# A change to a kernel

A Trainium2 kernel in Tile. Each change is traced through the code before it is run; then its result is given, and at the end why.

## The inputs

From the reference program:

~~~python
D_MODEL = 1024
BATCH = 1
SEQ = 1024
DEPTH = 1
ATTN_HEADS = 8
HEAD_DIM = 64
ATTN_WIDTH = ATTN_HEADS * HEAD_DIM
CONV_WIDTH = D_MODEL - ATTN_WIDTH
CONV_KERNEL = 31
D_FF = 2816
FFN_KERNEL = 3
BLOCK_Q = 128
IN_WIDTH = 3 * ATTN_WIDTH + 2 * CONV_WIDTH
EPS = 1e-6
kernel_name = "hybrid_stickbreak_conformer_convffn"
_drawn_inputs = setup_inputs
def setup_inputs(seed: int = 0) -> dict:
    key = jax.random.key(seed)
    ks = jax.random.split(key, 16)
    f32 = jnp.float32
    out_scale = (2.0 * DEPTH) ** -0.5
    def nrm(k, shape, s):
        return jax.random.normal(k, shape, f32) * s
    return {
        "x": jax.random.normal(ks[0], (BATCH, SEQ, D_MODEL), f32),
        "norm1_g": 1.0 + nrm(ks[1], (DEPTH, D_MODEL), 0.02),
        "w_in": nrm(ks[2], (DEPTH, D_MODEL, IN_WIDTH), D_MODEL ** -0.5),
        "q_norm_g": 1.0 + nrm(ks[3], (DEPTH, HEAD_DIM), 0.02),
        "k_norm_g": 1.0 + nrm(ks[4], (DEPTH, HEAD_DIM), 0.02),
        "conv_dw_w": nrm(ks[5], (DEPTH, CONV_KERNEL, CONV_WIDTH), CONV_KERNEL ** -0.5),
        "conv_dw_b": nrm(ks[6], (DEPTH, CONV_WIDTH), 0.01),
        "conv_ln_g": 1.0 + nrm(ks[7], (DEPTH, CONV_WIDTH), 0.02),
        "conv_ln_b": nrm(ks[8], (DEPTH, CONV_WIDTH), 0.01),
        "w_out": nrm(ks[9], (DEPTH, D_MODEL, D_MODEL), D_MODEL ** -0.5 * out_scale),
        "norm2_g": 1.0 + nrm(ks[10], (DEPTH, D_MODEL), 0.02),
        "w_up": nrm(ks[11], (DEPTH, D_MODEL, 2 * D_FF), D_MODEL ** -0.5),
        "ffn_dw_w": nrm(ks[12], (DEPTH, FFN_KERNEL, D_FF), FFN_KERNEL ** -0.5),
        "ffn_dw_b": nrm(ks[13], (DEPTH, D_FF), 0.01),
        "w_down": nrm(ks[14], (DEPTH, D_FF, D_MODEL), D_FF ** -0.5 * out_scale),
    }
def setup_inputs(seed=0):
    import zlib
    import numpy as np
    out = dict(_drawn_inputs(seed))
    spreads = {}
    factors = {'norm1_g': 5.309,
     'q_norm_g': 8.0,
     'k_norm_g': 8.0,
     'conv_dw_b': 8.0,
     'conv_ln_g': 22.666,
     'conv_ln_b': 46.503,
     'norm2_g': 5.506,
     'ffn_dw_b': 32.201}
    for name, (base, spread) in spreads.items():
        noise = np.random.default_rng([zlib.crc32(name.encode()), seed]).standard_normal(out[name].shape)
        drawn = base * np.exp(spread * noise) if base else spread * noise
        out[name] = __import__('jax').numpy.asarray(drawn.astype(out[name].dtype))
    for name, factor in factors.items():
        out[name] = (out[name] * factor).astype(out[name].dtype)
    return out
~~~

## The kernel

This version passes the check below.

~~~python
from contextlib import ExitStack, contextmanager
import concourse.bass as bass
import concourse.tile as tile
from concourse import mybir
from concourse._compat import with_exitstack
from concourse.masks import make_identity
F32 = mybir.dt.float32
F32R = mybir.dt.float32r
BF16 = mybir.dt.bfloat16
AF = mybir.ActivationFunctionType
ALU = mybir.AluOpType
AX = mybir.AxisListType
PSUM = bass.MemoryType.PSUM
P = 128
S = 1024
D = 1024
NT = S // P
ND = D // P
H = 8
DH = 64
CW = 512
KC = 31
DFF = 2816
NF = DFF // P
KF = 3
EPS = 1e-6
BIG = 1e30
CHUNKS = [3, 3, 3, 3, 3, 3, 2, 2]
LATE = 1 << 20
@with_exitstack
def kernel_body(
    ctx: ExitStack,
    tc: tile.TileContext,
    x: bass.AP,
    norm1_g: bass.AP,
    w_in: bass.AP,
    q_norm_g: bass.AP,
    k_norm_g: bass.AP,
    conv_dw_w: bass.AP,
    conv_dw_b: bass.AP,
    conv_ln_g: bass.AP,
    conv_ln_b: bass.AP,
    w_out: bass.AP,
    norm2_g: bass.AP,
    w_up: bass.AP,
    ffn_dw_w: bass.AP,
    ffn_dw_b: bass.AP,
    w_down: bass.AP,
    out: bass.AP,
):
    nc = tc.nc
    x, out = x[0], out[0]
    w_in, w_out, w_up, w_down = w_in[0], w_out[0], w_up[0], w_down[0]
    x_t = x.rearrange("(t p) d -> t p d", p=P)
    out_t = out.rearrange("(t p) d -> t p d", p=P)
    w_in_k = w_in.rearrange("(k p) n -> p k n", p=P)
    w_up_k = w_up.rearrange("(k p) n -> p k n", p=P)
    ctx.enter_context(nc.allow_low_precision("float32r operands are exact splits of float32"))
    ctx.enter_context(nc.allow_non_contiguous_dma("per-channel parameters"))
    def f32(ap):
        return ap.bitcast(F32)
    @contextmanager
    def late(offset=LATE):
        tc.cur_priority += offset
        yield
        tc.cur_priority -= offset
    cst = ctx.enter_context(tc.tile_pool(name="cst", bufs=1))
    psz = ctx.enter_context(tc.tile_pool(name="psz", bufs=2, space=PSUM))
    pss = ctx.enter_context(tc.tile_pool(name="pss", bufs=2, space=PSUM))
    pso = ctx.enter_context(tc.tile_pool(name="pso", bufs=2, space=PSUM))
    dram = ctx.enter_context(tc.tile_pool(name="dram", bufs=1, space=bass.MemoryType.DRAM))
    x_part = [dram.tile([P, D], F32, tag=f"xp{t}", name=f"x_part{t}") for t in range(NT)]
    def const(shape, dt, name):
        return cst.tile(shape, dt, tag=name, name=name)
    ident = const([P, P], F32, "ident")
    make_identity(nc, ident)
    ident_b = const([P, P], BF16, "ident_b")
    nc.vector.tensor_copy(ident_b, ident)
    zero_b = const([P, P], BF16, "zero_b")
    nc.vector.memset(zero_b, 0.0)
    mask_b = const([P, P], BF16, "mask_b")
    nc.gpsimd.affine_select(mask_b, zero_b, pattern=[[-1, P]], base=0, channel_multiplier=1,
                            compare_op=ALU.is_gt, fill=-BIG)
    expo = const([P, 16], F32, "expo")
    nc.vector.memset(expo, -0.5)
    cols_a = const([P, P], F32, "cols_a")
    cols_b = const([P, P], F32, "cols_b")
    NC = CW // P
    sizes = [("q", 1), ("k", 1), ("cb", NC), ("lg", NC), ("lb", NC), ("fb", NF), ("fw", KF * NF)]
    at, n_rows = {}, 0
    for name, size in sizes:
        at[name] = n_rows
        n_rows += size
    def load_params():
        rows = wp.tile([P, 2, P], F32, tag="raw", name="rows", bufs=2)
        rows_a, rows_b = rows[:, 0, :], rows[:, 1, :]
        for name, src in (("cb", conv_dw_b), ("lg", conv_ln_g), ("lb", conv_ln_b), ("fb", ffn_dw_b)):
            n = src.shape[1] // P
            nc.gpsimd.dma_start(rows_a[at[name]:at[name] + n, :], src[0].rearrange("(r p) -> r p", p=P))
        for name, src in (("q", q_norm_g), ("k", k_norm_g)):
            for j in range(2):
                nc.gpsimd.dma_start(rows_a[at[name]:at[name] + 1, j * DH:(j + 1) * DH], src)
        nc.gpsimd.dma_start(rows_a[at["fw"]:at["fw"] + KF * NF, :], ffn_dw_w[0].rearrange("j (f p) -> (j f) p", p=P))
        nc.gpsimd.dma_start(rows_b[:KC * NC, :], conv_dw_w[0].rearrange("j (c p) -> (j c) p", p=P))
        for rows, cols, n in ((rows_a, cols_a, n_rows), (rows_b, cols_b, KC * NC)):
            pt = pso.tile([P, 512], F32, tag="s", name="params")
            nc.tensor.transpose(pt[:, :n], rows[:n, :], ident[:n, :n])
            nc.vector.tensor_copy(cols[:, :n], pt[:, :n])
    def par(name, i):
        return cols_a[:, at[name] + i:at[name] + i + 1]
    def tap(c, j):
        return cols_b[:, j * NC + c:j * NC + c + 1]
    def rstd(dst, sums, scale):
        nc.gpsimd.tensor_scalar(dst, sums, scale, EPS, op0=ALU.mult, op1=ALU.add)
        nc.gpsimd.tensor_tensor(dst, dst, expo[:, :dst.shape[-1]], op=ALU.pow)
    def split(hi, lo, src):
        nc.scalar.copy(hi, src)
        nc.vector.tensor_tensor(lo, src, f32(hi), op=ALU.subtract)
    def mm3(ps, a_hi, a_lo, b_hi, b_lo, first, last):
        nc.tensor.matmul(ps, a_hi, b_hi, start=first, stop=False)
        nc.tensor.matmul(ps, a_hi, b_lo, start=False, stop=False)
        nc.tensor.matmul(ps, a_lo, b_hi, start=False, stop=last)
    small = ctx.enter_context(tc.tile_pool(name="small", bufs=4))
    mix_ctx = ExitStack()
    mixp = mix_ctx.enter_context(tc.tile_pool(name="mixp", bufs=1))
    mixed = mixp.tile([P, ND, S], F32, tag="mixed", name="mixed")
    qkv_ctx = ExitStack()
    qkvp = qkv_ctx.enter_context(tc.tile_pool(name="qkvp", bufs=6, reuse_waits="tile"))
    in_ctx = ExitStack()
    hp = in_ctx.enter_context(tc.tile_pool(name="hp", bufs=1, side="right", reuse_waits="tile"))
    wp = in_ctx.enter_context(tc.tile_pool(name="wp", bufs=2, side="right", reuse_waits="tile"))
    cp = in_ctx.enter_context(tc.tile_pool(name="cp", bufs=1, side="right", reuse_waits="tile"))
    h_hi = hp.tile([P, ND, S], F32R, tag="hh", name="h_hi")
    h_lo = hp.tile([P, ND, S], F32R, tag="hl", name="h_lo")
    g1 = mixed[:, 0, :]
    nc.scalar.dma_start(g1, norm1_g.to_broadcast([P, D]))
    def transposed(hi, lo, src, t):
        for i in range(2):
            pt = pss.tile([P, 4, P], F32, tag="s", name=f"hT{t}_{i}")
            for k in range(4):
                nc.tensor.transpose(pt[:, k, :], src[:, (4 * i + k) * P:(4 * i + k + 1) * P], ident)
            where = (slice(None), slice(4 * i, 4 * i + 4), slice(t * P, (t + 1) * P))
            split(hi[where], lo[where], pt)
    load_params()
    qgain = const([P, 1], F32, "qgain")
    nc.vector.tensor_scalar(qgain, par("q", 0), par("k", 0), DH ** -0.5, op0=ALU.mult, op1=ALU.mult)
    xs = [qkvp.tile([P, 2, D], F32, tag="qkv", name=f"x{j}") for j in range(NT // 2)]
    def norm_in(t):
        xt = xs[t // 2][:, t % 2, :]
        nc.sync.dma_start(xt, x_t[t])
        sq = small.tile([P, 1], F32, tag="sq", name=f"sq{t}")
        rs = small.tile([P, 1], F32, tag="rs", name=f"rs{t}")
        nc.scalar.activation(mixed[:, 1 + t % 3, :], xt, AF.Square, accum_out=sq)
        rstd(rs, sq, 1.0 / D)
        nc.vector.scalar_tensor_tensor(xt, xt, rs, g1, op0=ALU.mult, op1=ALU.mult)
        transposed(h_hi, h_lo, xt, t)
    def load_w(pool, src, shape, name, hi_tag="whl", bufs=8, raw_bufs=2):
        raw = pool.tile([P] + shape, F32, tag="raw", name=f"raw_{name}", bufs=raw_bufs)
        nc.sync.dma_start(raw, src)
        hi = pool.tile([P] + shape, F32R, tag=hi_tag, name=f"hi_{name}", bufs=bufs)
        lo = pool.tile([P] + shape, F32R, tag=hi_tag, name=f"lo_{name}", bufs=bufs)
        split(hi, lo, raw)
        return hi, lo
    qkv = {}
    def project(part, blk, before=None):
        col = {"q": 0, "k": 512, "v": 1024}[part] + blk * 256
        ws = [load_w(wp, w_in_k[:, 4 * i:4 * i + 4, col:col + 256], [4, 256], f"{part}{blk}_{i}") for i in range(2)]
        dst = qkvp.tile([P, NT, 256], F32, tag="qkv", name=f"{part}{blk}")
        qkv[part, blk] = dst
        for half in range(2):
            ps = psz.tile([P, 4, 256], F32, tag="z", name=f"{part}{blk}_{half}")
            for i in range(4):
                t = 4 * half + i
                if before:
                    before(t)
                tok = slice(t * P, (t + 1) * P)
                for k in range(ND):
                    hi, lo = ws[k // 4]
                    mm3(ps[:, i, :], h_hi[:, k, tok], h_lo[:, k, tok], hi[:, k % 4, :], lo[:, k % 4, :],
                        k == 0, k == ND - 1)
            d = dst[:, 4 * half:4 * half + 4, :]
            if part == "v":
                nc.scalar.copy(d, ps)
                continue
            sq = small.tile([P, 16], F32, tag="sq", name=f"sq_{part}{blk}_{half}")
            rs = small.tile([P, 16], F32, tag="rs", name=f"rs_{part}{blk}_{half}")
            dh = d.rearrange("p t (h d) -> p (t h) d", d=DH)
            ph = ps.rearrange("p t (h d) -> p (t h) d", d=DH)
            for i in range(16):
                nc.scalar.activation(dh[:, i, :], ph[:, i, :], AF.Square, accum_out=sq[:, i:i + 1])
            rstd(rs, sq, 1.0 / DH)
            for i in range(16):
                nc.scalar.activation(dh[:, i, :], ph[:, i, :], AF.Copy, scale=rs[:, i:i + 1])
    project("v", 0, before=norm_in)
    for c in range(CW // P):
        cpad = cp.tile([P, KC - 1 + S], F32, tag="cpad", name=f"cpad{c}", bufs=4)
        nc.vector.memset(cpad[:, :KC - 1], 0.0)
        body = cpad[:, KC - 1:]
        for part, base in (("b", 3 * 512 + CW), ("a", 3 * 512)):
            col = base + c * P
            hi, lo = load_w(wp, w_in_k[:, :, col:col + P], [ND, P], f"glu_{part}{c}")
            for n in range(2):
                cols = slice(n * 512, (n + 1) * 512)
                ps = (pss, pso)[n].tile([P, 512], F32, tag="s", name=f"glu_{part}{c}_{n}")
                for k in range(ND):
                    mm3(ps, hi[:, k, :], lo[:, k, :], h_hi[:, k, cols], h_lo[:, k, cols], k == 0, k == ND - 1)
                if part == "b":
                    nc.scalar.activation(body[:, cols], ps, AF.Sigmoid)
                else:
                    nc.vector.tensor_tensor(body[:, cols], ps, body[:, cols], op=ALU.mult)
        acc = mixed[:, 4 + c, :]
        with late():
            nc.vector.tensor_scalar(acc, cpad[:, 0:S], tap(c, 0), par("cb", c), op0=ALU.mult, op1=ALU.add)
            for j in range(1, KC):
                nc.vector.scalar_tensor_tensor(acc, cpad[:, j:j + S], tap(c, j), acc,
                                               op0=ALU.mult, op1=ALU.add)
    for part, blk in (("k", 0), ("q", 0), ("k", 1), ("q", 1), ("v", 1)):
        project(part, blk)
    in_ctx.close()
    at_ctx = ExitStack()
    ap_ = at_ctx.enter_context(tc.tile_pool(name="attn", bufs=2, side="right", reuse_waits="tile"))
    wo = at_ctx.enter_context(tc.tile_pool(name="wo", bufs=1, side="right", reuse_waits="tile"))
    def load_wo(wo, k0):
        ws = []
        for k in range(4):
            raw = wo.tile([P, D], F32, tag="raw", name=f"rawo{k0 + k}")
            nc.sync.dma_start(raw, w_out[(k0 + k) * P:(k0 + k + 1) * P, :])
            hi = wo.tile([P, D], F32R, tag=f"hi{k}", name=f"hio{k0 + k}")
            lo = wo.tile([P, D], F32R, tag=f"lo{k}", name=f"loo{k0 + k}")
            split(hi, lo, raw)
            ws.append((hi, lo))
        return ws
    def conv_norm():
        for n in range(2):
            ys = []
            for i in range(4):
                t = 4 * n + i
                pt = pss.tile([P, 512], F32, tag="s", name=f"ln{t}")
                for c in range(4):
                    nc.tensor.transpose(pt[:, c * P:(c + 1) * P], mixed[:, 4 + c, t * P:(t + 1) * P], ident)
                st = small.tile([P, 6], F32, tag="st", name=f"st{t}")
                mv = small.tile([P, 2], F32, tag="mv", name=f"mv{t}")
                rs = small.tile([P, 1], F32, tag="lr", name=f"lr{t}")
                nc.vector.bn_stats(st, pt)
                nc.vector.bn_aggr(mv, st)
                rstd(rs, mv[:, 1:2], 1.0)
                if i % 2 == 0:
                    ys.append(ap_.tile([P, 2, 512], F32, tag="xt", name=f"y{t}"))
                nc.vector.tensor_scalar(ys[-1][:, i % 2, :], pt, mv[:, 0:1], rs, op0=ALU.subtract, op1=ALU.mult)
            for c in range(4):
                pt = pso.tile([P, 512], F32, tag="s", name=f"lnT{n}_{c}")
                for i in range(4):
                    nc.tensor.transpose(pt[:, i * P:(i + 1) * P], ys[i // 2][:, i % 2, c * P:(c + 1) * P], ident)
                dst = mixed[:, 4 + c, n * 512:(n + 1) * 512]
                sg = ap_.tile([P, 512], F32, tag="mh", name=f"sg{n}_{c}")
                nc.scalar.activation(sg, pt, AF.Sigmoid, scale=par("lg", c), bias=par("lb", c))
                nc.scalar.activation(dst, pt, AF.Identity, scale=par("lg", c), bias=par("lb", c))
                nc.vector.tensor_tensor(dst, dst, sg, op=ALU.mult)
    def out_proj(pool, t, k0, ws, add):
        tok = slice(t * P, (t + 1) * P)
        hi = pool.tile([P, 4, P], F32R, tag="mh", name=f"mh{k0}_{t}", bufs=2)
        lo = pool.tile([P, 4, P], F32R, tag="ml", name=f"ml{k0}_{t}", bufs=2)
        split(hi, lo, mixed[:, k0:k0 + 4, tok])
        for n in range(2):
            cols = slice(n * 512, (n + 1) * 512)
            ps = pso.tile([P, 512], F32, tag="s", name=f"op{k0}_{t}_{n}")
            for k in range(4):
                mm3(ps, hi[:, k, :], lo[:, k, :], ws[k][0][:, cols], ws[k][1][:, cols], k == 0, k == 3)
            add(cols, ps)
    def out_proj_conv(t, ws):
        xt = ap_.tile([P, D], F32, tag="xt", name=f"xt{t}", bufs=2)
        nc.sync.dma_start(xt, x_t[t])
        def add(cols, ps):
            nc.vector.tensor_tensor(xt[:, cols], ps, xt[:, cols], op=ALU.add)
        out_proj(ap_, t, 4, ws, add)
        nc.sync.dma_start(x_part[t], xt)
    n_nb = 3
    nbs = [ap_.tile([P, S + 1], F32, tag=f"nb{i}", name=f"nb{i}", bufs=1) for i in range(n_nb)]
    for nb in nbs:
        nc.vector.memset(nb[:, S:S + 1], 1.0)
    turn = 0
    def prep_k(pair):
        blk, c0 = pair // 2, (pair % 2) * P
        kst = [ap_.tile([P, S], F32R, tag="kst", name=f"kst{2 * pair + e}", bufs=3) for e in range(2)]
        for half in range(2):
            cols = slice(half * 512, (half + 1) * 512)
            pt = pss.tile([P, 512], F32, tag="s", name=f"kT{pair}_{half}")
            for i in range(4):
                nc.tensor.transpose(pt[:, i * P:(i + 1) * P], qkv["k", blk][:, 4 * half + i, c0:c0 + P], ident)
            for e in range(2):
                a, b = slice(e * DH, (e + 1) * DH), slice((1 - e) * DH, (2 - e) * DH)
                nc.scalar.copy(kst[e][a, cols], pt[a, :])
                nc.vector.tensor_tensor(kst[e][b, cols], pt[a, :], f32(kst[e][a, cols]), op=ALU.subtract)
        return kst
    def prep_v(h):
        blk, c0, e = h // 4, (h % 4) * DH, h % 2
        v = qkv["v", blk][:, :, c0:c0 + DH]
        vst = ap_.tile([P, NT, 2, DH], F32R, tag="vst", name=f"vst{h}")
        nc.gpsimd.tensor_scalar(vst[:, :, e, :], v, 1.0, 0.0, op0=ALU.mult, op1=ALU.add)
        nc.gpsimd.tensor_tensor(vst[:, :, 1 - e, :], v, f32(vst[:, :, e, :]), op=ALU.subtract)
        return vst
    def prep_q(h, half):
        blk, c0 = h // 4, (h % 4) * DH
        qd = ap_.tile([P, 4, 2, DH], F32, tag="qd", name=f"qd{h}_{half}")
        src = qkv["q", blk][:, 4 * half:4 * half + 4, c0:c0 + DH]
        nc.gpsimd.tensor_scalar(qd, src.unsqueeze(2).to_broadcast([P, 4, 2, DH]), 1.0, 0.0,
                                op0=ALU.mult, op1=ALU.add)
        pt = pss.tile([P, 512], F32, tag="s", name=f"qT{h}_{half}")
        for i in range(4):
            nc.tensor.transpose(pt[:, i * P:(i + 1) * P], qd[:, i, :, :].rearrange("p a d -> p (a d)"), ident)
        qh = ap_.tile([P, 512], F32R, tag="qh", name=f"qh{h}_{half}")
        ql = ap_.tile([P, 512], F32R, tag="ql", name=f"ql{h}_{half}")
        nc.scalar.activation(qh, pt, AF.Identity, scale=qgain)
        nc.vector.scalar_tensor_tensor(ql, pt, qgain, f32(qh), op0=ALU.mult, op1=ALU.subtract)
        return qh, ql
    def weights(h, g, kst, q):
        nonlocal turn
        qh, ql = q
        wts = []
        for tb in (2 * g, 2 * g + 1):
            w = (tb + 1) * P
            z = psz.tile([P, S], F32, tag="z", name=f"z{h}_{tb}")
            tq = slice((tb % 4) * P, (tb % 4 + 1) * P)
            for n in range((w + 511) // 512):
                c1 = max(min(w, (n + 1) * 512), n * 512 + 256)
                cols = slice(n * 512, c1)
                nc.tensor.matmul(z[:, cols], qh[:, tq], kst[:, cols], start=True, stop=False)
                if tb // 4 == n:
                    nc.tensor.matmul(z[:, tb * P:w], ident_b, mask_b, start=False, stop=False)
                nc.tensor.matmul(z[:, cols], ql[:, tq], kst[:, cols], start=False, stop=True)
            nb = nbs[turn % n_nb]
            turn += 1
            o = S - w
            wt = ap_.tile([P, S], F32, tag="wt", name=f"wt{h}_{tb}", bufs=4)
            nc.scalar.activation(nb[:, o:S], z[:, :w], AF.Sigmoid, scale=-1.0)
            nc.scalar.activation(wt[:, :w], z[:, :w], AF.Sigmoid)
            rev = nb[:, S - 1:o - 1:-1] if o else nb[:, S - 1::-1]
            nc.vector.tensor_tensor_scan(rev, rev, rev, 1.0, op0=ALU.mult, op1=ALU.bypass)
            nc.vector.tensor_tensor(wt[:, :w], wt[:, :w], nb[:, o + 1:S + 1], op=ALU.mult)
            wts.append(wt)
        return wts
    po = None
    def values(h, g, wts, vst):
        nonlocal po
        e = h % 2
        if g % 2 == 0:
            po = pso.tile([P, 2, 256], F32, tag="s", name=f"po{h}_{g}")
        for sp in range(g + 1):
            pt = pss.tile([P, 2, 256], F32, tag="s", name=f"wT{h}_{g}_{sp}")
            for i in range(2):
                sb = 2 * sp + i
                for u in range(2):
                    dst = pt[:, i, u * P:(u + 1) * P]
                    if sb > 2 * g + u:
                        nc.tensor.matmul(dst, zero_b, ident_b, start=True, stop=True)
                    else:
                        nc.tensor.transpose(dst, wts[u][:, sb * P:(sb + 1) * P], ident)
            th = ap_.tile([P, 2, 256], F32R, tag="th", name=f"th{h}_{g}_{sp}")
            tl = ap_.tile([P, 2, 256], F32R, tag="tl", name=f"tl{h}_{g}_{sp}")
            split(th, tl, pt)
            for i in range(2):
                sb = 2 * sp + i
                vs = vst[:, sb, :, :].rearrange("p a d -> p (a d)")
                nc.tensor.matmul(po[:, g % 2, :], vs, th[:, i, :], start=sb == 0, stop=False)
                nc.tensor.matmul(po[:, g % 2, :], vs, tl[:, i, :], start=False, stop=sb == 2 * g + 1)
        if g % 2 == 1:
            a, b = slice(e * DH, (e + 1) * DH), slice((1 - e) * DH, (2 - e) * DH)
            dst = mixed[a, h // 2, (g // 2) * 512:(g // 2 + 1) * 512]
            flat = po.rearrange("p a t -> p (a t)")
            nc.scalar.copy(dst, flat[b, :])
            nc.vector.tensor_tensor(dst, flat[a, :], dst, op=ALU.add)
    NG = NT // 2
    ksts, vsts, qs = {}, {}, {}
    def prep(i):
        h, g = divmod(i, NG)
        if g == 0:
            if h % 2 == 0:
                ksts[h], ksts[h + 1] = prep_k(h // 2)
            vsts[h] = prep_v(h)
        if g % 2 == 0:
            qs[h, g // 2] = prep_q(h, g // 2)
    w_conv = None
    n_groups = H * NG
    prep(0)
    prep(1)
    wts = {}
    for i in range(n_groups + 1):
        if i < n_groups:
            h, g = divmod(i, NG)
            wts[i] = weights(h, g, ksts[h], qs[h, g // 2])
        if i + 2 < n_groups:
            prep(i + 2)
        if i > 0:
            h, g = divmod(i - 1, NG)
            values(h, g, wts.pop(i - 1), vsts[h])
            if i == NG:
                conv_norm()
                w_conv = load_wo(wo, 4)
            elif i % NG == 0:
                out_proj_conv(i // NG - 2, w_conv)
    out_proj_conv(NT - 1, w_conv)
    at_ctx.close()
    qkv_ctx.close()
    ffn = ctx.enter_context(tc.tile_pool(name="ffn", bufs=1, side="right", reuse_waits="tile"))
    h2_hi = ffn.tile([P, ND, S], F32R, tag="h2h", name="h2_hi")
    h2_lo = ffn.tile([P, ND, S], F32R, tag="h2l", name="h2_lo")
    x2 = [ffn.tile([P, D], F32, tag=f"x2{t}", name=f"x2_{t}") for t in range(NT)]
    wu = ctx.enter_context(tc.tile_pool(name="wu", bufs=2, side="right", reuse_waits="tile"))
    def load_up(f):
        return [load_w(wu, w_up_k[:, :, b + f * P:b + (f + 1) * P], [ND, P], f"up{f}_{b}", bufs=4)
                for b in (0, DFF)]
    op_ctx = ExitStack()
    wa = op_ctx.enter_context(tc.tile_pool(name="wa", bufs=1, reuse_waits="tile"))
    op = op_ctx.enter_context(tc.tile_pool(name="op", bufs=1, reuse_waits="tile"))
    g2 = op.tile([P, D], F32, tag="g2", name="g2")
    nc.scalar.dma_start(g2, norm2_g[0].rearrange("(o d) -> o d", o=1).to_broadcast([P, D]))
    w_attn = load_wo(wa, 0)
    w_first = None
    for t in range(NT):
        xt = x2[t]
        nc.sync.dma_start(xt, x_part[t])
        def add(cols, ps):
            nc.vector.tensor_tensor(xt[:, cols], ps, xt[:, cols], op=ALU.add)
        out_proj(op, t, 0, w_attn, add)
        sq = small.tile([P, 1], F32, tag="sq", name=f"sq2_{t}")
        rs = small.tile([P, 1], F32, tag="rs", name=f"rs2_{t}")
        junk = psz.tile([P, D], F32, tag="z", name=f"junk2_{t}")
        nc.scalar.activation(junk, xt, AF.Square, accum_out=sq)
        rstd(rs, sq, 1.0 / D)
        h2 = op.tile([P, D], F32, tag="h2", name=f"h2_{t}")
        nc.vector.scalar_tensor_tensor(h2, xt, rs, g2, op0=ALU.mult, op1=ALU.mult)
        transposed(h2_hi, h2_lo, h2, t)
        if t == 1:
            w_first = load_up(0)
    op_ctx.close()
    mix_ctx.close()
    fp = ctx.enter_context(tc.tile_pool(name="fp", bufs=2, reuse_waits="tile"))
    def load_down(f):
        raw = fp.tile([P, D], F32, tag="rawd", name=f"rawd{f}", bufs=1)
        nc.sync.dma_start(raw, w_down[f * P:(f + 1) * P, :])
        hi = fp.tile([P, D], F32R, tag="wd", name=f"hid{f}", bufs=2 * max(CHUNKS))
        lo = fp.tile([P, D], F32R, tag="wd", name=f"lod{f}", bufs=2 * max(CHUNKS))
        split(hi, lo, raw)
        return hi, lo
    def up(f, ws):
        zs = [psz.tile([P, S], F32, tag="z", name=f"up{f}_{b}") for b in range(2)]
        order = [(n, b) for n in range(2) for b in range(2)] if f == 0 else [(n, b) for b in range(2) for n in range(2)]
        for n, b in order:
            cols = slice(n * 512, (n + 1) * 512)
            hi, lo = ws[b]
            for k in range(ND):
                mm3(zs[b][:, cols], hi[:, k, :], lo[:, k, :], h2_hi[:, k, cols], h2_lo[:, k, cols],
                    k == 0, k == ND - 1)
        g, v = zs
        y = fp.tile([P, S], F32, tag="y", name=f"y{f}")
        nc.scalar.activation(y, g, AF.Identity, scale=par("fw", (KF - 1) * NF + f), bias=par("fb", f))
        for j in range(1, KF):
            nc.vector.scalar_tensor_tensor(y[:, j:], g[:, :S - j], par("fw", (KF - 1 - j) * NF + f), y[:, j:],
                                           op0=ALU.mult, op1=ALU.add)
        nc.scalar.activation(y, y, AF.Silu)
        nc.vector.tensor_tensor(y, v, y, op=ALU.mult)
        act = fp.tile([P, 2, S], F32R, tag="act", name=f"act{f}", bufs=max(CHUNKS) + 1)
        split(act[:, 0, :], act[:, 1, :], y)
        return act
    def down(acts, wds, last):
        for t in range(NT):
            tok = slice(t * P, (t + 1) * P)
            for n in range(2):
                cols = slice(n * 512, (n + 1) * 512)
                ps = pso.tile([P, 512], F32, tag="s", name=f"dn{acts[0][0]}_{t}_{n}")
                for i, ((_, act), (hi, lo)) in enumerate(zip(acts, wds)):
                    mm3(ps, act[:, 0, tok], act[:, 1, tok], hi[:, cols], lo[:, cols], i == 0, i == len(acts) - 1)
                nc.vector.tensor_tensor(x2[t][:, cols], ps, x2[t][:, cols], op=ALU.add)
            if last:
                nc.sync.dma_start(out_t[t], x2[t])
    f = 0
    before = None
    ups = w_first
    for n in CHUNKS:
        acts, wds = [], []
        for i in range(n):
            acts.append((f, up(f, ups)))
            f += 1
            if f < NF:
                ups = load_up(f)
            if i == 0 and before:
                down(*before, False)
            wds.append(load_down(f - 1))
        before = (acts, wds)
    down(*before, True)
_INS = ['x', 'norm1_g', 'w_in', 'q_norm_g', 'k_norm_g', 'conv_dw_w', 'conv_dw_b', 'conv_ln_g', 'conv_ln_b',
        'w_out', 'norm2_g', 'w_up', 'ffn_dw_w', 'ffn_dw_b', 'w_down']
_OUTS = [((1, 1024, 1024), 'float32')]
def kernel(**inputs):
    import numpy as _np
    import concourse.bacc as _bacc
    import concourse.tile as _tile
    from concourse import mybir as _mybir
    from concourse.bass_utils import run_bass_kernel_spmd as _run
    nc = _bacc.Bacc("TRN2", target_bir_lowering=False, num_devices=1)
    arrays, args = {}, []
    for name in _INS:
        a = _np.ascontiguousarray(inputs[name])
        arrays[f"in_{name}_dram"] = a
        args.append(nc.dram_tensor(f"in_{name}_dram", a.shape, _mybir.dt.from_np(a.dtype), kind="ExternalInput").ap())
    for i, (shape, dtype) in enumerate(_OUTS):
        dt = _mybir.dt.from_np(_np.dtype(dtype))
        args.append(nc.dram_tensor(f"out_{i}_dram", shape, dt, kind="ExternalOutput").ap())
    with _tile.TileContext(nc, schedule_with_timeline_sim=True) as tc:
        kernel_body(tc, *args)
    r = _run(nc, [arrays], core_ids=[0])
    got = tuple(r.results[0][f"out_{i}_dram"] for i in range(len(_OUTS)))
    return got[0]
~~~

## The check

Each version is built for the chip and then run in the instruction-level simulator with its race detector on. The run must end, and the outputs must be finite and agree with the reference within bounds. A version can fail by a data race, a semaphore race, a deadlock, NaN or inf, wrong values, a read of memory that it has not written, or a refusal by the build. The simulator fills memory that was never written with NaN and refuses most reads of bytes that still belong to an earlier tile. Tile gives a tile its slot at its first write; tiles of one tag take their slots in the order in which the code first writes them, while other ready work may be reordered; a deadlock over slots is found when the kernel is built.

## Change 1, to the kernel above

~~~diff
--- before.py
+++ after.py
@@ -76,6 +76,8 @@
     make_identity(nc, ident)
     ident_b = const([P, P], BF16, "ident_b")
     nc.vector.tensor_copy(ident_b, ident)
+    ident_r = const([P, P], F32R, "ident_r")
+    nc.vector.tensor_copy(ident_r, ident)
     zero_b = const([P, P], BF16, "zero_b")
     nc.vector.memset(zero_b, 0.0)
     mask_b = const([P, P], BF16, "mask_b")
@@ -130,8 +132,9 @@
     hp = in_ctx.enter_context(tc.tile_pool(name="hp", bufs=1, side="right", reuse_waits="tile"))
     wp = in_ctx.enter_context(tc.tile_pool(name="wp", bufs=2, side="right", reuse_waits="tile"))
     cp = in_ctx.enter_context(tc.tile_pool(name="cp", bufs=1, side="right", reuse_waits="tile"))
-    h_hi = hp.tile([P, ND, S], F32R, tag="hh", name="h_hi")
-    h_lo = hp.tile([P, ND, S], F32R, tag="hl", name="h_lo")
+    HS = S // 2
+    h_hi = [hp.tile([P, ND, HS], F32R, tag=f"hh{n}", name=f"h_hi{n}") for n in range(2)]
+    h_lo = [hp.tile([P, ND, HS], F32R, tag=f"hl{n}", name=f"h_lo{n}") for n in range(2)]
     g1 = mixed[:, 0, :]
     nc.scalar.dma_start(g1, norm1_g.to_broadcast([P, D]))
     def transposed(hi, lo, src, t):
@@ -139,8 +142,8 @@
             pt = pss.tile([P, 4, P], F32, tag="s", name=f"hT{t}_{i}")
             for k in range(4):
                 nc.tensor.transpose(pt[:, k, :], src[:, (4 * i + k) * P:(4 * i + k + 1) * P], ident)
-            where = (slice(None), slice(4 * i, 4 * i + 4), slice(t * P, (t + 1) * P))
-            split(hi[where], lo[where], pt)
+            where = (slice(None), slice(4 * i, 4 * i + 4), slice((t % 4) * P, (t % 4 + 1) * P))
+            split(hi[t // 4][where], lo[t // 4][where], pt)
     load_params()
     qgain = const([P, 1], F32, "qgain")
     nc.vector.tensor_scalar(qgain, par("q", 0), par("k", 0), DH ** -0.5, op0=ALU.mult, op1=ALU.mult)
@@ -173,10 +176,10 @@
                 t = 4 * half + i
                 if before:
                     before(t)
-                tok = slice(t * P, (t + 1) * P)
+                tok = slice(i * P, (i + 1) * P)
                 for k in range(ND):
                     hi, lo = ws[k // 4]
-                    mm3(ps[:, i, :], h_hi[:, k, tok], h_lo[:, k, tok], hi[:, k % 4, :], lo[:, k % 4, :],
+                    mm3(ps[:, i, :], h_hi[half][:, k, tok], h_lo[half][:, k, tok], hi[:, k % 4, :], lo[:, k % 4, :],
                         k == 0, k == ND - 1)
             d = dst[:, 4 * half:4 * half + 4, :]
             if part == "v":
@@ -203,7 +206,7 @@
                 cols = slice(n * 512, (n + 1) * 512)
                 ps = (pss, pso)[n].tile([P, 512], F32, tag="s", name=f"glu_{part}{c}_{n}")
                 for k in range(ND):
-                    mm3(ps, hi[:, k, :], lo[:, k, :], h_hi[:, k, cols], h_lo[:, k, cols], k == 0, k == ND - 1)
+                    mm3(ps, hi[:, k, :], lo[:, k, :], h_hi[n][:, k, :], h_lo[n][:, k, :], k == 0, k == ND - 1)
                 if part == "b":
                     nc.scalar.activation(body[:, cols], ps, AF.Sigmoid)
                 else:
@@ -220,88 +223,90 @@
     at_ctx = ExitStack()
     ap_ = at_ctx.enter_context(tc.tile_pool(name="attn", bufs=2, side="right", reuse_waits="tile"))
     wo = at_ctx.enter_context(tc.tile_pool(name="wo", bufs=1, side="right", reuse_waits="tile"))
-    def load_wo(wo, k0):
-        ws = []
-        for k in range(4):
-            raw = wo.tile([P, D], F32, tag="raw", name=f"rawo{k0 + k}")
-            nc.sync.dma_start(raw, w_out[(k0 + k) * P:(k0 + k + 1) * P, :])
-            hi = wo.tile([P, D], F32R, tag=f"hi{k}", name=f"hio{k0 + k}")
-            lo = wo.tile([P, D], F32R, tag=f"lo{k}", name=f"loo{k0 + k}")
-            split(hi, lo, raw)
-            ws.append((hi, lo))
-        return ws
-    def conv_norm():
-        for n in range(2):
-            ys = []
+    ys = {}
+    def conv_norm(t):
+        pt = pss.tile([P, 512], F32, tag="s", name=f"ln{t}")
+        for c in range(4):
+            nc.tensor.transpose(pt[:, c * P:(c + 1) * P], mixed[:, 4 + c, t * P:(t + 1) * P], ident)
+        st = small.tile([P, 6], F32, tag="st", name=f"st{t}")
+        mv = small.tile([P, 2], F32, tag="mv", name=f"mv{t}")
+        rs = small.tile([P, 1], F32, tag="lr", name=f"lr{t}")
+        nc.vector.bn_stats(st, pt)
+        nc.vector.bn_aggr(mv, st)
+        rstd(rs, mv[:, 1:2], 1.0)
+        if t % 2 == 0:
+            ys[t // 2] = ap_.tile([P, 2, 512], F32, tag="xt", name=f"y{t}", bufs=2)
+        nc.vector.tensor_scalar(ys[t // 2][:, t % 2, :], pt, mv[:, 0:1], rs, op0=ALU.subtract, op1=ALU.mult)
+    def conv_swish(n, c):
+        pt = pss.tile([P, 512], F32, tag="s", name=f"lnT{n}_{c}")
+        for i in range(4):
+            nc.tensor.transpose(pt[:, i * P:(i + 1) * P], ys[2 * n + i // 2][:, i % 2, c * P:(c + 1) * P], ident)
+        dst = mixed[:, 4 + c, n * 512:(n + 1) * 512]
+        sg = ap_.tile([P, 512], F32, tag="mh", name=f"sg{n}_{c}", bufs=1)
+        nc.scalar.activation(sg, pt, AF.Sigmoid, scale=par("lg", c), bias=par("lb", c))
+        nc.scalar.activation(dst, pt, AF.Identity, scale=par("lg", c), bias=par("lb", c))
+        nc.vector.tensor_tensor(dst, dst, sg, op=ALU.mult)
+    def load_wo(wo, raws, k):
+        raw = raws.tile([P, D], F32, tag="xt", name=f"rawo{k}", bufs=2)
+        nc.sync.dma_start(raw, w_out[k * P:(k + 1) * P, :])
+        hi = wo.tile([P, D], F32R, tag=f"hi{k % 4}", name=f"hio{k}")
+        lo = wo.tile([P, D], F32R, tag=f"lo{k % 4}", name=f"loo{k}")
+        split(hi, lo, raw)
+        return hi, lo
+    def out_proj(pool, bufs, t, k0, ws, add):
+        tok = slice(t * P, (t + 1) * P)
+        parts = {}
+        def piece(n, kk):
+            cols = slice(n * 512, (n + 1) * 512)
+            if not parts:
+                parts["hi"] = pool.tile([P, 4, P], F32R, tag="mh", name=f"mh{k0}_{t}", bufs=bufs)
+                parts["lo"] = pool.tile([P, 4, P], F32R, tag="ml", name=f"ml{k0}_{t}", bufs=bufs)
+                split(parts["hi"], parts["lo"], mixed[:, k0:k0 + 4, tok])
+            if kk == 0:
+                parts["ps"] = pso.tile([P, 512], F32, tag="s", name=f"op{k0}_{t}_{n}")
+            for k in (kk, kk + 1):
+                mm3(parts["ps"], parts["hi"][:, k, :], parts["lo"][:, k, :], ws[k][0][:, cols], ws[k][1][:, cols],
+                    k == 0, k == 3)
+            if kk == 2:
+                add(n, cols, parts["ps"])
+        return [lambda n=n, kk=kk: piece(n, kk) for n in range(2) for kk in (0, 2)]
+    w_conv = {}
+    def out_proj_conv(t):
+        tile_of = {}
+        def add(n, cols, ps):
+            if n == 0:
+                tile_of["x"] = ap_.tile([P, D], F32, tag="xt", name=f"xt{t}", bufs=2)
+                nc.sync.dma_start(tile_of["x"], x_t[t])
+            xt = tile_of["x"]
+            nc.vector.tensor_tensor(xt[:, cols], ps, xt[:, cols], op=ALU.add)
+            if n == 1:
+                nc.sync.dma_start(x_part[t], xt)
+        return out_proj(ap_, 1, t, 4, w_conv, add)
+    n_nb = 4
+    nbs = []
+    turn = 0
+    def token_split(src, name, tag, bufs, e=0):
+        t = ap_.tile([P, NT, 2, DH], F32R, tag=tag, name=name, bufs=bufs)
+        nc.gpsimd.tensor_scalar(t[:, :, e, :], src, 1.0, 0.0, op0=ALU.mult, op1=ALU.add)
+        nc.gpsimd.tensor_tensor(t[:, :, 1 - e, :], src, f32(t[:, :, e, :]), op=ALU.subtract)
+        return t
+    def prep_k(h):
+        blk, c0 = h // 4, (h % 4) * DH
+        kst = ap_.tile([P, S], F32R, tag="kst", name=f"kst{h}", bufs=2)
+        khl = token_split(qkv["k", blk][:, :, c0:c0 + DH], f"khl{h}", "khl", 1)
+        for half in range(2):
+            pt = pss.tile([P, 512], F32R, tag="s", name=f"kT{h}_{half}")
             for i in range(4):
-                t = 4 * n + i
-                pt = pss.tile([P, 512], F32, tag="s", name=f"ln{t}")
-                for c in range(4):
-                    nc.tensor.transpose(pt[:, c * P:(c + 1) * P], mixed[:, 4 + c, t * P:(t + 1) * P], ident)
-                st = small.tile([P, 6], F32, tag="st", name=f"st{t}")
-                mv = small.tile([P, 2], F32, tag="mv", name=f"mv{t}")
-                rs = small.tile([P, 1], F32, tag="lr", name=f"lr{t}")
-                nc.vector.bn_stats(st, pt)
-                nc.vector.bn_aggr(mv, st)
-                rstd(rs, mv[:, 1:2], 1.0)
-                if i % 2 == 0:
-                    ys.append(ap_.tile([P, 2, 512], F32, tag="xt", name=f"y{t}"))
-                nc.vector.tensor_scalar(ys[-1][:, i % 2, :], pt, mv[:, 0:1], rs, op0=ALU.subtract, op1=ALU.mult)
-            for c in range(4):
-                pt = pso.tile([P, 512], F32, tag="s", name=f"lnT{n}_{c}")
-                for i in range(4):
-                    nc.tensor.transpose(pt[:, i * P:(i + 1) * P], ys[i // 2][:, i % 2, c * P:(c + 1) * P], ident)
-                dst = mixed[:, 4 + c, n * 512:(n + 1) * 512]
-                sg = ap_.tile([P, 512], F32, tag="mh", name=f"sg{n}_{c}")
-                nc.scalar.activation(sg, pt, AF.Sigmoid, scale=par("lg", c), bias=par("lb", c))
-                nc.scalar.activation(dst, pt, AF.Identity, scale=par("lg", c), bias=par("lb", c))
-                nc.vector.tensor_tensor(dst, dst, sg, op=ALU.mult)
-    def out_proj(pool, t, k0, ws, add):
-        tok = slice(t * P, (t + 1) * P)
-        hi = pool.tile([P, 4, P], F32R, tag="mh", name=f"mh{k0}_{t}", bufs=2)
-        lo = pool.tile([P, 4, P], F32R, tag="ml", name=f"ml{k0}_{t}", bufs=2)
-        split(hi, lo, mixed[:, k0:k0 + 4, tok])
-        for n in range(2):
-            cols = slice(n * 512, (n + 1) * 512)
-            ps = pso.tile([P, 512], F32, tag="s", name=f"op{k0}_{t}_{n}")
-            for k in range(4):
-                mm3(ps, hi[:, k, :], lo[:, k, :], ws[k][0][:, cols], ws[k][1][:, cols], k == 0, k == 3)
-            add(cols, ps)
-    def out_proj_conv(t, ws):
-        xt = ap_.tile([P, D], F32, tag="xt", name=f"xt{t}", bufs=2)
-        nc.sync.dma_start(xt, x_t[t])
-        def add(cols, ps):
-            nc.vector.tensor_tensor(xt[:, cols], ps, xt[:, cols], op=ALU.add)
-        out_proj(ap_, t, 4, ws, add)
-        nc.sync.dma_start(x_part[t], xt)
-    n_nb = 3
-    nbs = [ap_.tile([P, S + 1], F32, tag=f"nb{i}", name=f"nb{i}", bufs=1) for i in range(n_nb)]
-    for nb in nbs:
-        nc.vector.memset(nb[:, S:S + 1], 1.0)
-    turn = 0
-    def prep_k(pair):
-        blk, c0 = pair // 2, (pair % 2) * P
-        kst = [ap_.tile([P, S], F32R, tag="kst", name=f"kst{2 * pair + e}", bufs=3) for e in range(2)]
-        for half in range(2):
-            cols = slice(half * 512, (half + 1) * 512)
-            pt = pss.tile([P, 512], F32, tag="s", name=f"kT{pair}_{half}")
-            for i in range(4):
-                nc.tensor.transpose(pt[:, i * P:(i + 1) * P], qkv["k", blk][:, 4 * half + i, c0:c0 + P], ident)
-            for e in range(2):
-                a, b = slice(e * DH, (e + 1) * DH), slice((1 - e) * DH, (2 - e) * DH)
-                nc.scalar.copy(kst[e][a, cols], pt[a, :])
-                nc.vector.tensor_tensor(kst[e][b, cols], pt[a, :], f32(kst[e][a, cols]), op=ALU.subtract)
+                nc.tensor.transpose(pt[:, i * P:(i + 1) * P],
+                                    khl[:, 4 * half + i, :, :].rearrange("p a d -> p (a d)"), ident_r)
+            nc.scalar.copy(kst[:, half * 512:(half + 1) * 512], f32(pt))
         return kst
     def prep_v(h):
-        blk, c0, e = h // 4, (h % 4) * DH, h % 2
-        v = qkv["v", blk][:, :, c0:c0 + DH]
-        vst = ap_.tile([P, NT, 2, DH], F32R, tag="vst", name=f"vst{h}")
-        nc.gpsimd.tensor_scalar(vst[:, :, e, :], v, 1.0, 0.0, op0=ALU.mult, op1=ALU.add)
-        nc.gpsimd.tensor_tensor(vst[:, :, 1 - e, :], v, f32(vst[:, :, e, :]), op=ALU.subtract)
-        return vst
+        blk, c0 = h // 4, (h % 4) * DH
+        return token_split(qkv["v", blk][:, :, c0:c0 + DH], f"vst{h}", "vst", 2, e=h % 2)
     def prep_q(h, half):
         blk, c0 = h // 4, (h % 4) * DH
-        qd = ap_.tile([P, 4, 2, DH], F32, tag="qd", name=f"qd{h}_{half}")
+        qd = ap_.tile([P, 4, 2, DH], F32, tag="qd", name=f"qd{h}_{half}", bufs=1)
         src = qkv["q", blk][:, 4 * half:4 * half + 4, c0:c0 + DH]
         nc.gpsimd.tensor_scalar(qd, src.unsqueeze(2).to_broadcast([P, 4, 2, DH]), 1.0, 0.0,
                                 op0=ALU.mult, op1=ALU.add)
@@ -313,14 +318,28 @@
         nc.scalar.activation(qh, pt, AF.Identity, scale=qgain)
         nc.vector.scalar_tensor_tensor(ql, pt, qgain, f32(qh), op0=ALU.mult, op1=ALU.subtract)
         return qh, ql
-    def weights(h, g, kst, q):
+    NG = NT // 2
+    n_groups = H * NG
+    ksts, vsts, qs, wts, nbq = {}, {}, {}, {}, {}
+    po = None
+    def prep(i):
+        h, g = divmod(i, NG)
+        if g == 0:
+            ksts[h] = prep_k(h)
+        if g % 2 == 0:
+            qs[h, g // 2] = prep_q(h, g // 2)
+        if g == 0:
+            vsts[h] = prep_v(h)
+    def scores(i, u):
         nonlocal turn
-        qh, ql = q
-        wts = []
-        for tb in (2 * g, 2 * g + 1):
-            w = (tb + 1) * P
-            z = psz.tile([P, S], F32, tag="z", name=f"z{h}_{tb}")
-            tq = slice((tb % 4) * P, (tb % 4 + 1) * P)
+        h, g = divmod(i, NG)
+        tb = 2 * g + u
+        w = (tb + 1) * P
+        qh, ql = qs[h, g // 2]
+        kst = ksts[h]
+        z = psz.tile([P, S], F32, tag="z", name=f"z{h}_{tb}")
+        tq = slice((tb % 4) * P, (tb % 4 + 1) * P)
+        def products():
             for n in range((w + 511) // 512):
                 c1 = max(min(w, (n + 1) * 512), n * 512 + 256)
                 cols = slice(n * 512, c1)
@@ -328,82 +347,100 @@
                 if tb // 4 == n:
                     nc.tensor.matmul(z[:, tb * P:w], ident_b, mask_b, start=False, stop=False)
                 nc.tensor.matmul(z[:, cols], ql[:, tq], kst[:, cols], start=False, stop=True)
-            nb = nbs[turn % n_nb]
-            turn += 1
-            o = S - w
-            wt = ap_.tile([P, S], F32, tag="wt", name=f"wt{h}_{tb}", bufs=4)
-            nc.scalar.activation(nb[:, o:S], z[:, :w], AF.Sigmoid, scale=-1.0)
-            nc.scalar.activation(wt[:, :w], z[:, :w], AF.Sigmoid)
-            rev = nb[:, S - 1:o - 1:-1] if o else nb[:, S - 1::-1]
-            nc.vector.tensor_tensor_scan(rev, rev, rev, 1.0, op0=ALU.mult, op1=ALU.bypass)
-            nc.vector.tensor_tensor(wt[:, :w], wt[:, :w], nb[:, o + 1:S + 1], op=ALU.mult)
-            wts.append(wt)
-        return wts
-    po = None
-    def values(h, g, wts, vst):
-        nonlocal po
-        e = h % 2
-        if g % 2 == 0:
-            po = pso.tile([P, 2, 256], F32, tag="s", name=f"po{h}_{g}")
-        for sp in range(g + 1):
-            pt = pss.tile([P, 2, 256], F32, tag="s", name=f"wT{h}_{g}_{sp}")
-            for i in range(2):
-                sb = 2 * sp + i
+        nb = nbs[turn % n_nb]
+        turn += 1
+        o = S - w
+        wt = ap_.tile([P, S], F32, tag="wt", name=f"wt{h}_{tb}", bufs=6)
+        wts[i, u], nbq[i, u] = wt, nb
+        return [products,
+                lambda: nc.scalar.activation(nb[:, o:S], z[:, :w], AF.Sigmoid, scale=-1.0),
+                lambda: nc.scalar.activation(wt[:, :w], z[:, :w], AF.Sigmoid)]
+    def weights(i, u):
+        w = (2 * (i % NG) + u + 1) * P
+        o = S - w
+        wt, nb = wts[i, u], nbq[i, u]
+        rev = nb[:, S - 1:o - 1:-1] if o else nb[:, S - 1::-1]
+        return [lambda: nc.vector.tensor_tensor_scan(rev, rev, rev, 1.0, op0=ALU.mult, op1=ALU.bypass),
+                lambda: nc.vector.tensor_tensor(wt[:, :w], wt[:, :w], nb[:, o + 1:S + 1], op=ALU.mult)]
+    def values(i, sp):
+        h, g = divmod(i, NG)
+        vst = vsts[h]
+        d = {}
+        def turned():
+            nonlocal po
+            if g % 2 == 0 and sp == 0:
+                po = pso.tile([P, 2, 256], F32, tag="s", name=f"po{h}_{g}")
+            d["po"] = po
+            d["pt"] = pt = pss.tile([P, 2, 256], F32, tag="s", name=f"wT{h}_{g}_{sp}")
+            for j in range(2):
+                sb = 2 * sp + j
                 for u in range(2):
-                    dst = pt[:, i, u * P:(u + 1) * P]
+                    dst = pt[:, j, u * P:(u + 1) * P]
                     if sb > 2 * g + u:
                         nc.tensor.matmul(dst, zero_b, ident_b, start=True, stop=True)
                     else:
-                        nc.tensor.transpose(dst, wts[u][:, sb * P:(sb + 1) * P], ident)
-            th = ap_.tile([P, 2, 256], F32R, tag="th", name=f"th{h}_{g}_{sp}")
-            tl = ap_.tile([P, 2, 256], F32R, tag="tl", name=f"tl{h}_{g}_{sp}")
-            split(th, tl, pt)
-            for i in range(2):
-                sb = 2 * sp + i
+                        nc.tensor.transpose(dst, wts[i, u][:, sb * P:(sb + 1) * P], ident)
+        def high():
+            d["th"] = ap_.tile([P, 2, 256], F32R, tag="th", name=f"th{h}_{g}_{sp}")
+            nc.scalar.copy(d["th"], d["pt"])
+        def low():
+            d["tl"] = ap_.tile([P, 2, 256], F32R, tag="tl", name=f"tl{h}_{g}_{sp}")
+            nc.vector.tensor_tensor(d["tl"], d["pt"], f32(d["th"]), op=ALU.subtract)
+        def products():
+            for j in range(2):
+                sb = 2 * sp + j
                 vs = vst[:, sb, :, :].rearrange("p a d -> p (a d)")
-                nc.tensor.matmul(po[:, g % 2, :], vs, th[:, i, :], start=sb == 0, stop=False)
-                nc.tensor.matmul(po[:, g % 2, :], vs, tl[:, i, :], start=False, stop=sb == 2 * g + 1)
-        if g % 2 == 1:
-            a, b = slice(e * DH, (e + 1) * DH), slice((1 - e) * DH, (2 - e) * DH)
-            dst = mixed[a, h // 2, (g // 2) * 512:(g // 2 + 1) * 512]
-            flat = po.rearrange("p a t -> p (a t)")
-            nc.scalar.copy(dst, flat[b, :])
-            nc.vector.tensor_tensor(dst, flat[a, :], dst, op=ALU.add)
-    NG = NT // 2
-    ksts, vsts, qs = {}, {}, {}
-    def prep(i):
+                nc.tensor.matmul(d["po"][:, g % 2, :], vs, d["th"][:, j, :], start=sb == 0, stop=False)
+                nc.tensor.matmul(d["po"][:, g % 2, :], vs, d["tl"][:, j, :], start=False, stop=sb == 2 * g + 1)
+        return [turned, high, low, products]
+    def finish(i):
         h, g = divmod(i, NG)
-        if g == 0:
-            if h % 2 == 0:
-                ksts[h], ksts[h + 1] = prep_k(h // 2)
-            vsts[h] = prep_v(h)
-        if g % 2 == 0:
-            qs[h, g // 2] = prep_q(h, g // 2)
-    w_conv = None
-    n_groups = H * NG
-    prep(0)
-    prep(1)
-    wts = {}
-    for i in range(n_groups + 1):
-        if i < n_groups:
-            h, g = divmod(i, NG)
-            wts[i] = weights(h, g, ksts[h], qs[h, g // 2])
-        if i + 2 < n_groups:
-            prep(i + 2)
-        if i > 0:
-            h, g = divmod(i - 1, NG)
-            values(h, g, wts.pop(i - 1), vsts[h])
-            if i == NG:
-                conv_norm()
-                w_conv = load_wo(wo, 4)
-            elif i % NG == 0:
-                out_proj_conv(i // NG - 2, w_conv)
-    out_proj_conv(NT - 1, w_conv)
+        e = h % 2
+        a, b = slice(e * DH, (e + 1) * DH), slice((1 - e) * DH, (2 - e) * DH)
+        dst = mixed[a, h // 2, (g // 2) * 512:(g // 2 + 1) * 512]
+        flat = po.rearrange("p a t -> p (a t)")
+        nc.scalar.copy(dst, flat[b, :])
+        nc.vector.tensor_tensor(dst, flat[a, :], dst, op=ALU.add)
+    between = [lambda t=t: conv_norm(t) for t in range(4)]
+    between += [lambda c=c: conv_swish(0, c) for c in range(4)]
+    between += [lambda t=t: conv_norm(t) for t in range(4, 8)]
+    between += [lambda c=c: conv_swish(1, c) for c in range(4)]
+    between += [lambda k=k: w_conv.__setitem__(k, load_wo(wo, ap_, 4 + k)) for k in range(4)]
+    for t in range(NT):
+        between += out_proj_conv(t)
+    n_between = len(between)
+    at_value = {"t": (0, 1, 4, 6), "h": (2, 3, 5, 7), "l": (2.1, 3.2, 5.2, 7.1), "p": (3.3, 5.3, 7.2, 7.3)}
+    at_score = ((1.5, 2.5, 3.1), (4.2, 5.1, 6.2))
+    at_weight = ((0.5, 2.6), (4.1, 6.1))
+    with tc.manual_schedule(engines={mybir.EngineType.PE, mybir.EngineType.Activation, mybir.EngineType.DVE}):
+        prep(0)
+        for i in range(n_nb):
+            nbs.append(ap_.tile([P, S + 1], F32, tag=f"nb{i}", name=f"nb{i}", bufs=1))
+            nc.vector.memset(nbs[i][:, S:S + 1], 1.0)
+        for i in range(-2, n_groups):
+            seq = []
+            if 0 <= i:
+                for sp in range(i % NG + 1):
+                    seq += [(at_value[w][sp], f) for w, f in zip("thlp", values(i, sp))]
+            if 0 <= i + 1 < n_groups:
+                for u in range(2):
+                    seq += list(zip(at_weight[u], weights(i + 1, u)))
+            if i + 2 < n_groups:
+                for u in range(2):
+                    seq += list(zip(at_score[u], scores(i + 2, u)))
+            for _, f in sorted(seq, key=lambda e: e[0]):
+                f()
+            if i >= 0 and i % 2 == 1:
+                finish(i)
+            if i + 3 < n_groups:
+                prep(i + 3)
+            for _ in range((i + 3) * n_between // (n_groups + 2) - (i + 2) * n_between // (n_groups + 2)):
+                between.pop(0)()
     at_ctx.close()
     qkv_ctx.close()
     ffn = ctx.enter_context(tc.tile_pool(name="ffn", bufs=1, side="right", reuse_waits="tile"))
-    h2_hi = ffn.tile([P, ND, S], F32R, tag="h2h", name="h2_hi")
-    h2_lo = ffn.tile([P, ND, S], F32R, tag="h2l", name="h2_lo")
+    h2_hi = [ffn.tile([P, ND, HS], F32R, tag=f"h2h{n}", name=f"h2_hi{n}") for n in range(2)]
+    h2_lo = [ffn.tile([P, ND, HS], F32R, tag=f"h2l{n}", name=f"h2_lo{n}") for n in range(2)]
     x2 = [ffn.tile([P, D], F32, tag=f"x2{t}", name=f"x2_{t}") for t in range(NT)]
     wu = ctx.enter_context(tc.tile_pool(name="wu", bufs=2, side="right", reuse_waits="tile"))
     def load_up(f):
@@ -414,14 +451,15 @@
     op = op_ctx.enter_context(tc.tile_pool(name="op", bufs=1, reuse_waits="tile"))
     g2 = op.tile([P, D], F32, tag="g2", name="g2")
     nc.scalar.dma_start(g2, norm2_g[0].rearrange("(o d) -> o d", o=1).to_broadcast([P, D]))
-    w_attn = load_wo(wa, 0)
+    w_attn = [load_wo(wa, wa, k) for k in range(4)]
     w_first = None
     for t in range(NT):
         xt = x2[t]
         nc.sync.dma_start(xt, x_part[t])
-        def add(cols, ps):
+        def add(n, cols, ps):
             nc.vector.tensor_tensor(xt[:, cols], ps, xt[:, cols], op=ALU.add)
-        out_proj(op, t, 0, w_attn, add)
+        for f in out_proj(op, 2, t, 0, w_attn, add):
+            f()
         sq = small.tile([P, 1], F32, tag="sq", name=f"sq2_{t}")
         rs = small.tile([P, 1], F32, tag="rs", name=f"rs2_{t}")
         junk = psz.tile([P, D], F32, tag="z", name=f"junk2_{t}")
@@ -449,7 +487,7 @@
             cols = slice(n * 512, (n + 1) * 512)
             hi, lo = ws[b]
             for k in range(ND):
-                mm3(zs[b][:, cols], hi[:, k, :], lo[:, k, :], h2_hi[:, k, cols], h2_lo[:, k, cols],
+                mm3(zs[b][:, cols], hi[:, k, :], lo[:, k, :], h2_hi[n][:, k, :], h2_lo[n][:, k, :],
                     k == 0, k == ND - 1)
         g, v = zs
         y = fp.tile([P, S], F32, tag="y", name=f"y{f}")
~~~

### Trace

1. Hunks in order.
- `ident_r`: new [P,P] F32R constant, 512 bytes.
- `h_hi`/`h_lo`: two half tiles each, indexed by `t // 4`, `half` and `n`.
- `conv_norm`, `conv_swish`, `load_wo`, `out_proj`: cut into pieces. Raw `w_out` rows move to tag "xt" with two slots, in whichever pool is passed as `raws`.
- `prep_k`: per head, through `khl` and F32R transposes. Tags `kst`, `khl`, `qd`, `wt`, `nb`, `mh` and `ml` change slot counts.
- Attention: lists of lambdas sorted by position, emitted under `tc.manual_schedule` for PE, Activation and DVE.
- FFN: `h2_hi`/`h2_lo` halved, `w_attn = [load_wo(wa, wa, k) ...]`, `add` takes `n`.

2. Half tiles. For t=0, 5 and 7, `transposed` writes tile 0 columns 0:128, tile 1 columns 128:256 and tile 1 columns 384:512. `project` reads `h_hi[half]` at `slice(i * P, ...)` with t = 4*half+i, which is the same place. The GLU and `up` read all of half n for output columns n*512. Does any reader run before its writer? In `project("v", 0, before=norm_in)`, `before(t)` precedes the read of token t. The indices agree and the bytes are written.

3. `prep_k`. `token_split(..., e=0)` gives [hi, lo] per token. Transposing the flattened pair puts hi in partitions 0:64 and lo in 64:128. `qd` holds q twice, so either placement gives q·(hi+lo), and `qgain` has both 64-row copies. Input, identity and output of the transpose are all F32R, and `ident_r` is written by VectorE before use. PSUM receives 4-byte elements, and ScalarE reads them as F32. The Trainium skill restricts VectorE and ScalarE PSUM writes to 4-byte dtypes, and neither engine writes a narrower one here. GpSimd touches only SBUF in `token_split`. No illegal operand appears.

4. Pipeline warm-up. `prep(0)` makes kst0, q(0,0) and vst0. Trip i=-2 runs scores(0). Trip -1 runs weights(0) and scores(1), then `prep(2)` makes q(0,1). Trip 0 runs values(0), weights(1) and scores(2), whose q exists. Trip 1 ends with `prep(4)` for head 1, and trip 2 runs scores(4). On the last trip, i=31, only values(31) and `finish(31)` remain. Every dictionary key is set before it is read.

5. Can in-order engines wait on a slot whose release is emitted later? Take g=3. The order is t0, t1, h0, l0, h1, l1, p0, t2, h2, l2, p1, t3, h3, l3, p2, p3. `pss` has two slots: t2 comes after l0 and l1, and t3 after l2. `th` has two: h2 comes after p0, h3 after p1. `tl` follows likewise.
- `wt` needs groups i, i+1 and i+2, six tiles for six slots.
- `nb`: groups i+1 and i+2 hold four, and nb(i,0) was last read in trip i-1.
- `z`: two slots, with readers at 2.5/3.1 and 5.1/6.2.
- `kst`: head h' is made at the end of trip 4h'-3, after its scores(4h'-1); the slot it takes is from h'-2.
- `qh`/`ql` and `vst` release one half or one head earlier.
No wait points backwards.

6. `pso`: `po` is open over two trips, and an output projection piece may stay open between kk=0 and kk=2. With 52 pieces over 34 trips, one or two run per trip. At most one projection tile and one `po` are open, and `finish` precedes the next `po`. Slots come from a free pool, so two suffice. `start` appears only at k==0 of a tile holding a bank alone. In `po`, the g-odd start clears bits, not data, after the g-even group has ended.

7. "xt" in `ap_`: ys0 and ys1 are released by conv_swish(0,*), then ys2 and ys3, then four raws, each released by its `split`, then one xt per t. `mh` with one slot carries `sg`, then each `mh` piece after the prior t's last product. Swish n=0 overwrites tokens 0:512 only after conv_norm(0..3) has read them. The late taps feed `mixed[:, 4 + c]`; how the manual region places earlier low-priority DVE work is not printed, but those taps depend on nothing inside the region. No cycle shows.

8. Space in attention, bytes per partition: kst 8192, khl 4096, vst 8192, qd 2048, qh+ql 8192, nb 4×4128=16512, wt 24576, th+tl 8192, xt 8192, mh+ml 4096, summing to 92288. `wo` without raw is 32768. mixed is 32768 and qkv 49152. cst is 512+256×3+64+1024+32+512=2912, small is 256+256+128×3=896. Total 210784. The Trainium skill gives about 208 KiB usable, 212992 bytes, so it fits by 2208.

9. Space in the second output projection. `load_wo(wa, wa, k)` now allocates `raws.tile(..., tag="xt", ..., bufs=2)` in `wa`, where one raw slot existed before. Pools live together:
- right: h2 halves 65536, x2 32768, wu raw 2×4096=8192 and whl 4×4096=16384, giving 122880;
- left: mixed 32768 (`mix_ctx` closes after the loop), wa hi/lo 32768, wa "xt" 8192, op g2 4096, mh 4096, ml 4096, h2 4096, giving 90112;
- cst 2912 and small 896.
Total 216800 bytes.

10. Is a term misread? The old version with one raw slot and no `ident_r` is 216800−4096−512 = 212192, under 212992 by 800, consistent with passing. `mh` and `ml` in `op` keep `bufs=2`. qkv and attention are closed first, so they are excluded. `reuse_waits="tile"` governs waits on reused space; it does not close mixed, wu or wa, all of which hold live tiles in the loop. The new sum exceeds the limit by 3808 bytes, about 3.7 KiB.

11. After `op_ctx` and `mix_ctx`: 122880 plus fp (4096+24576+8192+32768=69632) and constants 3808 is 196320, which fits. `add(n, cols, ps)` matches its caller, and f is reset to 0 after the loop.

12. Weighing. Data flow, slots and accumulation all trace clean. The one fault is the second 4 KiB raw slot in `wa`, which pushes the projection phase past usable SBUF. It is independent of schedule and would be met at the build. The remaining doubt is the exact usable size and how tightly pools are packed. The forecast is a refusal for lack of space.

Verdict before the run: the build refuses it (chance of passing: 27 in 100).

### Result

The version was refused by the build.

~~~text
ValueError: Not enough space for pool "op" with 16 kb per partition, max_allocated=0 in MemoryType.SB. There was 12.125 kb per partition left
  Pool allocated at kernel.py:451
  line 548, in kernel: kernel_body(tc, *args)
~~~

## Trying a fix

Step 9 found this fault. Pool "op" is its g2, mh, ml and h2, 16 KiB; 12.125 KiB remained, so 3968 bytes are missing. The extra 4096-byte "xt" slot in `wa` is the excess. One raw slot there suffices; attention's two can stay.

~~~diff
--- before.py
+++ after.py
@@ -247,6 +247,6 @@
         nc.scalar.activation(dst, pt, AF.Identity, scale=par("lg", c), bias=par("lb", c))
         nc.vector.tensor_tensor(dst, dst, sg, op=ALU.mult)
-    def load_wo(wo, raws, k):
-        raw = raws.tile([P, D], F32, tag="xt", name=f"rawo{k}", bufs=2)
+    def load_wo(wo, raws, k, bufs=2):
+        raw = raws.tile([P, D], F32, tag="xt", name=f"rawo{k}", bufs=bufs)
         nc.sync.dma_start(raw, w_out[k * P:(k + 1) * P, :])
         hi = wo.tile([P, D], F32R, tag=f"hi{k % 4}", name=f"hio{k}")
@@ -452,5 +452,5 @@
     g2 = op.tile([P, D], F32, tag="g2", name="g2")
     nc.scalar.dma_start(g2, norm2_g[0].rearrange("(o d) -> o d", o=1).to_broadcast([P, D]))
-    w_attn = [load_wo(wa, wa, k) for k in range(4)]
+    w_attn = [load_wo(wa, wa, k, 1) for k in range(4)]
     w_first = None
     for t in range(NT):
~~~

Freeing 4096 bytes in `wa` leaves 16.125 KiB for the 16 KiB of "op", a margin of 128 bytes. With one slot each raw row waits for the previous `split`, as in the passing kernel, so no cycle arises. Attention keeps two "xt" slots. The remaining risk is a fault the refusal hid, above all a deadlock in the manual schedule around the late taps, since slot deadlocks are found only when the kernel is built. A pass is likelier than not. Chance of passing: 75 in 100.

The patched version passed the check.

The run confirms that one raw slot in `wa` lets the build succeed and that the scheduled attention passes the check; the patched version was not run on a chip. The patch cures the fault. It gives up one overlap: in the second output projection the next row's load waits for the previous `split`. Attention keeps both "xt" slots. Nothing printed shows the same slip elsewhere.

## Why change 1 failed

The deciding rule is the allocator's, shown by the message: a pool must fit in what the pools live beside it leave free in each partition. The slot counts come from the code. Before the change, `tag="raw"` in a pool entered with `bufs=1` held the helper to one raw row in either phase. `ident_r` adds 512 bytes, but taking it away alone would not close the gap.

On a chip. The build refuses this version, so no program exists and nothing reaches a chip.

The trace in hindsight. The forecast was right, and by the right cause: step 9 decided it. Step 10 is false in "exceeds the limit by 3808 bytes": the message gives 16384 − 12416 = 3968. Its "under 212992 by 800" becomes 640 by the same figures (12416 + 4096 + 512 − 16384); 160 bytes are missing from the trace's account, and the printed code does not show where. Step 8's "fits by 2208" would shrink to 2048 if those bytes are taken there too; the refusal fell on `op`, and the patched version passed with the attention sizes unchanged. Step 4 is false in "only values(31) and `finish(31)` remain": trip 31 also runs the last two pieces of `between`, since 34 × 52 // 34 − 33 × 52 // 34 = 2. Step 6 is too wide in "only at k==0 of a tile holding a bank alone": the two halves of `po` share a bank, and each has its start at `sb == 0`, as the step's next sentence allows. Neither bears on the space. Step 7 left open how the late taps are placed, which is not printed; the patched version's pass settles for the check that they close no cycle, and likewise that the slot orders of step 5 hold.

To carry over. When a helper's raw tile moves to a shared tag with an explicit `bufs`, add up every pool the helper is called with, in each phase where that pool is live: a slot free in one pool can be a new 4096 bytes per partition in another.
